# A change to a kernel

A Trainium2 kernel in Tile. Each change is traced through the code before it is run; then its result is given, and at the end why.

## The inputs

From the reference program:

~~~python
D_MODEL = 1024
BATCH = 1
SEQ = 1024
DEPTH = 2
N_A = DEPTH // 2
N_B = DEPTH - N_A
CHUNK = 128
D_GATE = D_MODEL
N_GROUPS = 8
GROUP_DIM = D_GATE // N_GROUPS
N_HEADS = 8
HEAD_DIM = 64
V_DIM = 2 * HEAD_DIM
QK_WIDTH = N_HEADS * 2 * HEAD_DIM
V_WIDTH = N_HEADS * V_DIM
Q_BLOCK = 128
D_FF = int(math.ceil(8 * D_MODEL / 3 / 256) * 256)
EPS = 1e-6
kernel_name = "yoco_gmlp_diffattn_alibi_swiglu"
_drawn_inputs = setup_inputs
def setup_inputs(seed: int = 0) -> dict:
    key = jax.random.key(seed)
    ks = jax.random.split(key, 20)
    f32 = jnp.float32
    def w(k, shape, fan_in):
        return jax.random.normal(k, shape, f32) * (fan_in ** -0.5)
    def gain(k, shape):
        return 1.0 + 0.05 * jax.random.normal(k, shape, f32)
    return {
        "x": jax.random.normal(ks[0], (BATCH, SEQ, D_MODEL), f32),
        "a_norm": gain(ks[1], (N_A, D_MODEL)),
        "a_w_in": w(ks[2], (N_A, D_MODEL, 2 * D_GATE), D_MODEL),
        "a_v_norm": gain(ks[3], (N_A, D_GATE)),
        "a_w_sp": w(ks[4], (N_A, N_GROUPS, CHUNK, CHUNK), CHUNK),
        "a_b_sp": 1.0 + 0.1 * jax.random.normal(ks[5], (N_A, N_GROUPS, CHUNK), f32),
        "a_w_out": w(ks[6], (N_A, D_GATE, D_MODEL), D_GATE),
        "ffn_norm": gain(ks[7], (DEPTH, D_MODEL)),
        "ffn_w_gu": w(ks[8], (DEPTH, D_MODEL, 2 * D_FF), D_MODEL),
        "ffn_w_down": w(ks[9], (DEPTH, D_FF, D_MODEL), D_FF),
        "kv_norm": gain(ks[10], (D_MODEL,)),
        "kv_w": w(ks[11], (D_MODEL, QK_WIDTH + V_WIDTH), D_MODEL),
        "b_norm": gain(ks[12], (N_B, D_MODEL)),
        "b_w_q": w(ks[13], (N_B, D_MODEL, QK_WIDTH), D_MODEL),
        "b_lambda": 0.1 * jax.random.normal(ks[14], (N_B, 4, HEAD_DIM), f32),
        "b_subln": gain(ks[15], (N_B, V_DIM)),
        "b_w_o": w(ks[16], (N_B, V_WIDTH, D_MODEL), V_WIDTH),
        "final_norm": gain(ks[17], (D_MODEL,)),
    }
def setup_inputs(seed=0):
    import zlib
    import numpy as np
    out = dict(_drawn_inputs(seed))
    spreads = {}
    factors = {'b_norm': 2.912}
    for name, (base, spread) in spreads.items():
        noise = np.random.default_rng([zlib.crc32(name.encode()), seed]).standard_normal(out[name].shape)
        drawn = base * np.exp(spread * noise) if base else spread * noise
        out[name] = __import__('jax').numpy.asarray(drawn.astype(out[name].dtype))
    for name, factor in factors.items():
        out[name] = (out[name] * factor).astype(out[name].dtype)
    return out
~~~

## The kernel

This version passes the check below. Parts that the changes do not touch are left out, as marked.

~~~python
import math
from contextlib import ExitStack
import concourse.bass as bass
import concourse.tile as tile
from concourse import mybir
from concourse.masks import make_identity
from concourse._compat import with_exitstack
F32 = mybir.dt.float32
F32R = mybir.dt.float32r
BF16 = mybir.dt.bfloat16
AF = mybir.ActivationFunctionType
ALU = mybir.AluOpType
PSUM = bass.MemoryType.PSUM
P = 128
D = 1024
S = 1024
KD = D // P
NT = S // P
FF = 2816
NF = FF // P
H = 8
EPS = 1e-6
BIG = 3.0e38
MANUAL = {mybir.EngineType.PE}
LAM_INIT = 0.8 - 0.6 * math.exp(-0.3 * 1)
@with_exitstack
def trunk(ctx, tc, out, x, a_norm, w_in, gv, w_spT, b_sp, w_out, ffn_norm, w_gu, w_down,
          kv_norm, w_k, w_v, b_norm, w_q, b_lambda, b_subln, w_o, final_norm):
    nc = tc.nc
    V, A, G, T = nc.vector, nc.scalar, nc.gpsimd, nc.tensor
    def pool(stack, name, bufs=1, **kw):
        return stack.enter_context(tc.tile_pool(name=name, bufs=bufs, reuse_waits="tile", **kw))
    def right(stack, name, bufs=1):
        return pool(stack, name, bufs, side="right")
    const = ctx.enter_context(tc.tile_pool(name="const", bufs=1))
    sm = pool(ctx, "small", 4)
    xs = pool(ctx, "xs", 8)
    ident = const.tile([P, P], F32, name="ident")
    make_identity(nc, ident)
    mhalf = const.tile([P, 1], F32, name="mhalf")
    V.memset(mhalf, -0.5)
    junk = const.tile([P, D], BF16, name="junk")
    def col(ap, n, name):
        t = const.tile([P, n], F32, name=name)
        G.dma_start(out=t, in_=ap)
        return t
    def bcast(p, ap, name, n=D, **kw):
        t = p.tile([P, n], F32, name=name, **kw)
        G.dma_start(out=t, in_=ap.partition_broadcast(P))
        return t
    def new_x(src=None):
        ts = []
        for t in range(NT):
            ts.append(xs.tile([P, D], F32, name="x", tag="xs"))
            if src is not None:
                nc.sync.dma_start(out=ts[t], in_=src[t])
        return ts
    def rstd_of(ss, scale, name):
        m = sm.tile([P, 1], F32, name=name + "_m", tag="s_m")
        V.tensor_scalar(m, ss, scale, EPS, ALU.mult, ALU.add)
        r = sm.tile([P, 1], F32, name=name + "_r", tag="s_r")
        G.tensor_tensor(r, m, mhalf, op=ALU.pow)
        return r
    def rms(xt, hn, gain):
        ss = sm.tile([P, 1], F32, name="ss", tag="s_ss")
        A.activation(junk, xt, AF.Square, accum_out=ss)
        r = rstd_of(ss, 1.0 / D, "rms")
        if gain is None:
            V.tensor_scalar(hn, xt, r, None, ALU.mult)
        else:
            V.scalar_tensor_tensor(hn, xt, r, gain, ALU.mult, ALU.mult)
    def split(hi, lo, src):
        A.copy(hi, src)
        V.tensor_tensor(lo, src, hi.bitcast(F32), op=ALU.subtract)
    def transpose4(trp, src):
        ps = trp.tile([P, 4, P], F32, name="tr")
        for k in range(4):
            T.transpose(ps[:, k], src[:, k * P:(k + 1) * P], ident)
        return ps
    def split_T(trp, src, hi, lo, t):
        c = slice((t % 4) * P, (t % 4) * P + P)
        for j in range(2):
            ps = transpose4(trp, src[:, j * 512:j * 512 + 512])
            split(hi[:, 4 * j:4 * j + 4, c], lo[:, 4 * j:4 * j + 4, c], ps)
    def new_hT(hp):
        hi, lo = [], []
        for h in range(2):
            hi.append(hp.tile([P, KD, 512], F32R, name="hT_hi", tag="hT"))
            lo.append(hp.tile([P, KD, 512], F32R, name="hT_lo", tag="hT"))
        return hi, lo
    class Pieces:
        def __init__(self, raw_pool, raw_tag, w_pools, pattern):
            self.raw, self.raw_tag, self.w, self.pattern, self.n = raw_pool, raw_tag, w_pools, pattern, 0
        def __call__(self, ap, gain=None):
            raw = self.raw.tile([P, 1024], F32, name="raw", tag=self.raw_tag)
            nc.sync.dma_start(out=raw, in_=ap)
            if gain is not None:
                v = raw.rearrange("p (k c) -> p k c", k=gain.shape[1])
                G.tensor_tensor(v, v, gain, op=ALU.mult)
            p = self.w[self.pattern[self.n % len(self.pattern)]]
            self.n += 1
            hi = p.tile([P, 1024], F32R, name="w_hi")
            lo = p.tile([P, 1024], F32R, name="w_lo")
            split(hi, lo, raw)
            return hi, lo
    def mm3(ps, terms):
        n = len(terms)
        for i, ((ah, al), (bh, bl)) in enumerate(terms):
            T.matmul(ps, ah, bh, start=(i == 0), stop=False)
            T.matmul(ps, ah, bl, start=False, stop=False)
            T.matmul(ps, al, bh, start=False, stop=(i == n - 1))
    def proj_rows(mmp, hT, get_piece, ncb, post):
        hi, lo = hT
        for cb in range(ncb):
            ws = [get_piece(cb, kp) for kp in range(4)]
            for t in range(NT):
                h, c = t // 4, slice((t % 4) * P, (t % 4) * P + P)
                ps = mmp.tile([P, 512], F32, name="mm")
                terms = []
                for k in range(KD):
                    wh, wl = ws[k // 2]
                    cs = slice((k % 2) * 512, (k % 2) * 512 + 512)
                    terms.append(((hi[h][:, k, c], lo[h][:, k, c]), (wh[:, cs], wl[:, cs])))
                mm3(ps, terms)
                post(cb, t, ps)
    x_v = x.rearrange("(t p) d -> t p d", p=P)
    out_v = out.rearrange("(t p) d -> t p d", p=P)
    xscr = [tc.dram_tile([NT, P, D], F32, name=f"xscr{i}") for i in range(4)]
    ascr = [tc.dram_tile([NF, P, S], F32, name=f"ascr{i}") for i in range(2)]
    vscr = tc.dram_tile([H, P, NT, 2 * P], F32R, name="vscr")
    oscr = tc.dram_tile([2, P, H, S], F32R, name="oscr")
    def ffn_up(xt, layer, ascr, xscr):
        with ExitStack() as st:
            b_t4 = pool(st, f"gT4{layer}")
            op = pool(st, f"gs{layer}", 2)
            sp = pool(st, f"gS{layer}")
            raw1 = pool(st, f"graw1{layer}")
            w1 = pool(st, f"gw1{layer}", 2)
            raw0 = pool(st, f"graw0{layer}")
            b_11 = pool(st, f"gB11{layer}")
            b_21 = pool(st, f"gB21{layer}")
            gp = pool(st, f"ggain{layer}")
            b_t3 = right(st, f"gT3{layer}")
            b_22 = right(st, f"gB22{layer}")
            b_t2 = right(st, f"gT2{layer}")
            b_t1 = right(st, f"gT1{layer}")
            mmp = pool(st, f"gmm{layer}", 2, space=PSUM)
            trp = pool(st, f"gtr{layer}", 2, space=PSUM)
            hi, lo = {}, {}
            for n, p in (("B11", b_11), ("B21", b_21), ("T1", b_t1), ("T2", b_t2), ("B22", b_22), ("T3", b_t3), ("T4", b_t4)):
                hi[n] = p.tile([P, 4, 512], F32R, name=n + "h")
                lo[n] = p.tile([P, 4, 512], F32R, name=n + "l")
            gb = bcast(gp, ffn_norm[layer], "gb")
            def put(n, t, src):
                c = slice((t % 4) * P, (t % 4) * P + P)
                split(hi[n][:, :, c], lo[n][:, :, c], transpose4(trp, src))
            left, rest = slice(0, 512), slice(512, 1024)
            for t in range(NT):
                nc.sync.dma_start(out=xscr[t], in_=xt[t])
                rms(xt[t], xt[t], gb)
                if t < 4:
                    put("B11", t, xt[t][:, left])
                    put("B21", t, xt[t][:, rest])
                else:
                    p = xt[t - 4]
                    V.tensor_tensor(p[:, left], xt[t][:, left], p[:, left], op=ALU.subtract)
                    put("T1", t, p[:, left])
                    V.tensor_tensor(p[:, left], xt[t][:, rest], p[:, left], op=ALU.subtract)
                    put("T2", t, p[:, left])
            n_w, n_raw = [0], [0]
            def weight(src):
                i = n_w[0]
                n_w[0] += 1
                if i < 8 or i % 7 < 2:
                    w = w1.tile([P, 2, 4, P], F32R, name="wg")
                else:
                    w = xs.tile([P, 2, 4, P], F32R, name="wg", tag="xs")
                split(w[:, 0], w[:, 1], src)
                return w
            def product(ps, w, b, start):
                for k in range(4):
                    T.matmul(ps, w[:, 0, k], hi[b][:, k], start=start and k == 0, stop=False, skip_group_check=not start)
                    T.matmul(ps, w[:, 0, k], lo[b][:, k], start=False, stop=False, skip_group_check=not start)
                    T.matmul(ps, w[:, 1, k], hi[b][:, k], start=False, stop=k == 3, skip_group_check=not start)
            def unit(j, gu, res):
                raw = (raw1 if n_raw[0] % 2 else raw0).tile([P, 2, 2, 4, P], F32, name="graw")
                n_raw[0] += 1
                nc.sync.dma_start(out=raw.rearrange("p a b k c -> p (a b k c)"), in_=w_gu[layer, j, gu])
                a11, a12, a21, a22 = raw[:, 0, 0], raw[:, 0, 1], raw[:, 1, 0], raw[:, 1, 1]
                s = {n: sp.tile([P, 4, P], F32, name=n) for n in ("S1", "S2", "S3", "S4")}
                G.tensor_tensor(s["S1"], a21, a22, op=ALU.add)
                G.tensor_tensor(s["S2"], s["S1"], a11, op=ALU.subtract)
                G.tensor_tensor(s["S4"], a12, s["S2"], op=ALU.subtract)
                G.tensor_tensor(s["S3"], a11, a21, op=ALU.subtract)
                X = mmp.tile([P, 512], F32, name="X")
                Y = mmp.tile([P, 512], F32, name="Y")
                Z = mmp.tile([P, 512], F32, name="Z")
                def snap(name, src):
                    r = op.tile([P, 512], F32, name=f"{name}{gu}", bufs=2 - gu)
                    A.copy(r, src)
                    return r
# ... lines 202 to 209 left out
                yield
                product(X, weight(s["S3"]), "T3", False)
                V.tensor_tensor(c22, c22, X, op=ALU.add)
                product(Z, weight(s["S4"]), "B22", False)
                V.tensor_tensor(c12, c12, Z, op=ALU.add)
                product(X, weight(a22), "T4", False)
                res += [c11, c12, X, c22]
            def gate(g):
                c11, c12, X, c22 = g
                c21 = op.tile([P, 512], F32, name="c210")
                for c in (c11, c22, c12):
                    A.activation(c, c, AF.Silu)
                A.activation(c21, X, AF.Silu)
                return c11, c12, c21, c22
            def finish(j, g, u):
                c11, c12, c21, c22 = g
                d11, d12, X, d22 = u
                for c, d, ch, h in ((c11, d11, j, 0), (c22, d22, j + NF // 2, 1), (c12, d12, j, 1), (c21, X, j + NF // 2, 0)):
                    V.tensor_tensor(c, c, d, op=ALU.mult)
                    nc.sync.dma_start(out=ascr[ch, :, h * 512:h * 512 + 512], in_=c)
            g, u = [], []
            first = [unit(0, 0, g), unit(0, 1, u)]
            for f in first:
                next(f)
            for t in range(4, NT):
                p = xt[t - 4]
                put("B22", t, xt[t][:, rest])
                G.tensor_tensor(xt[t][:, left], xt[t][:, rest], xt[t][:, left], op=ALU.subtract)
                put("T3", t, xt[t][:, left])
                G.tensor_tensor(p[:, rest], p[:, rest], p[:, left], op=ALU.subtract)
                put("T4", t, p[:, rest])
            for _ in first[0]:
                pass
            gg = gate(g)
            for _ in first[1]:
                pass
            finish(0, gg, u)
# ... lines 247 to 254 left out
    def ffn_down(layer, ascr, xscr, finish):
        with ExitStack() as st:
            d23 = right(st, f"d23{layer}", 2)
            cp = right(st, f"comb{layer}", 5)
            d01 = right(st, f"d01{layer}", 2)
            dz = right(st, f"dz{layer}", 1)
            psp = [pool(st, f"dps{i}{layer}", 1, space=PSUM) for i in range(2)]
            step_of = [0]
            half = NF // 2
            def load(js):
                rs = []
                for _ in js:
                    p = (d01, d01, d23, d23, dz)[step_of[0] % 5]
                    step_of[0] += 1
                    rs.append(p.tile([P, 10, 512], F32, name="draw"))
                for part in range(2):
                    for r, j in zip(rs, js):
                        c, b = j + part * half, 4 * part
                        nc.sync.dma_start(out=r[:, b:b + 4:2], in_=ascr[c].rearrange("p (h c) -> p h c", h=2))
                        nc.sync.dma_start(out=r[:, b + 1:b + 4:2], in_=w_down[layer, c].rearrange("p (h c) -> p h c", h=2))
                return rs
            def sums(r, which):
                A11, B11, A21, B12, A12, B21, A22, B22, S, T1 = (r[:, i] for i in range(10))
                if which == 0:
                    V.tensor_tensor(S, A21, A22, op=ALU.add)
                    V.tensor_tensor(T1, B12, B11, op=ALU.subtract)
                    G.tensor_tensor(A21, A11, A21, op=ALU.subtract)
                    G.tensor_tensor(B12, B22, B12, op=ALU.subtract)
                elif which == 1:
                    V.tensor_tensor(A11, S, A11, op=ALU.subtract)
                    V.tensor_tensor(B11, B22, T1, op=ALU.subtract)
                elif which == 2:
                    V.tensor_tensor(S, A12, A11, op=ALU.subtract)
                else:
                    G.tensor_tensor(B22, B21, B11, op=ALU.subtract)
            def product(ps, rs, pair, a_first, start, tile_outer=False):
                n = len(rs)
                ops = []
                for r in rs:
                    h = cp.tile([P, 2, 512], F32R, name="ch")
                    l = cp.tile([P, 2, 512], F32R, name="cl")
                    A.copy(h, r[:, pair:pair + 2])
                    V.tensor_tensor(l, r[:, pair:pair + 2], h.bitcast(F32), op=ALU.subtract)
                    ops.append((h, l))
                a, b = (0, 1) if a_first else (1, 0)
                order = [(i, m) for i in range(n) for m in range(4)]
                if tile_outer:
                    order = [(i, m) for m in range(4) for i in range(n)]
                for i, m in order:
# ... lines 304 to 307 left out
                    T.matmul(ps[m], l[:, a, c], h[:, b], start=False, stop=i == n - 1, skip_group_check=not start)
            def add(ps, half, cb):
                for m in range(4):
                    d = xt[half * 4 + m][:, cb * 512:cb * 512 + 512]
                    V.tensor_tensor(d, d, ps[m], op=ALU.add)
            four = lambda p: [p.tile([P, 512], F32, name=f"d{m}") for m in range(4)]
            xt = None
            j0 = 0
            for g, n in enumerate((2, 3, 3, 3)):
# ... lines 317 to 322 left out
                X = four(px)
                product(X, rs, 0, True, True)
                add(X, 0, 0)
                Z = four(pz)
# ... lines 327 to 340 left out
                Y = four(pz)
# ... lines 342 to 348 left out
                product(X, rs, 6, True, False, tile_outer=last)
                add(X, 1, 0)
                if last:
                    for t in range(4, 8):
                        finish(xt, t)
            return xt
    with ExitStack() as front:
        hp = right(front, "hT0", 4)
        mmp = pool(front, "mm0", 4, space=PSUM)
        trp = pool(front, "tr0", 2, space=PSUM)
        hT = new_hT(hp)
        uz = ([], [])
        with ExitStack() as st:
            gp = pool(st, "gmlp")
            tp = pool(st, "gtmp", 2)
            wp = [pool(st, "w0", 6)]
            rawp = pool(st, "raw0", 3)
            scp = pool(st, "sc0", 2, space=PSUM)
            piece = Pieces(rawp, "raw", wp, (0,))
            gb = bcast(gp, a_norm, "gb_a")
            for t in range(NT):
                xt = tp.tile([P, D], F32, name="x_in")
                nc.sync.dma_start(out=xt, in_=x_v[t])
                hn = tp.tile([P, D], F32, name="hn")
                rms(xt, hn, gb)
                split_T(trp, hn, hT[0][t // 4], hT[1][t // 4], t)
            gvb = bcast(gp, gv, "gvb")
            bsp = col(b_sp, H, "bsp")
            wsp_raw = rawp.tile([P, 1024], F32, name="raw")
            nc.sync.dma_start(out=wsp_raw, in_=w_spT)
            for g in range(H):
                gs = slice(g * P, g * P + P)
                G.affine_select(out=wsp_raw[:, gs], in_=wsp_raw[:, gs], pattern=[[1, P]],
                                compare_op=ALU.is_ge, fill=0.0, base=0, channel_multiplier=-1)
            sp_h = gp.tile([P, 1024], F32R, name="sp_h")
            sp_l = gp.tile([P, 1024], F32R, name="sp_l")
            split(sp_h, sp_l, wsp_raw)
            e = new_x()
            def spatial(h):
                for g in range(H):
                    gs = slice(g * P, g * P + P)
                    vh = tp.tile([P, 4, P], F32R, name="vh")
                    vl = tp.tile([P, 4, P], F32R, name="vl")
                    for j in range(4):
                        split(vh[:, j], vl[:, j], e[4 * h + j][:, gs])
                    ps = scp.tile([P, 512], F32, name="sc")
                    mm3(ps, [((sp_h[:, gs], sp_l[:, gs]),
                              (vh.rearrange("p j c -> p (j c)"), vl.rearrange("p j c -> p (j c)")))])
                    for j in range(4):
                        A.activation(e[4 * h + j][:, gs], ps[:, j * P:(j + 1) * P], AF.Identity, bias=bsp[:, g:g + 1])
            def post_in(cb, t, ps):
                cs = slice((cb % 2) * 512, (cb % 2) * 512 + 512)
                if cb < 2:
                    A.activation(e[t][:, cs], ps, AF.Gelu_apprx_tanh)
                    if cb == 1:
                        st6 = sm.tile([P, 2, 6], F32, name="st6")
                        for j in range(2):
                            V.bn_stats(st6[:, j], e[t][:, j * 512:(j + 1) * 512])
                        mv = sm.tile([P, 2], F32, name="mv")
                        V.bn_aggr(mv, st6)
                        r = rstd_of(mv[:, 1:2], 1.0, "ln")
                        V.tensor_scalar(e[t], e[t], mv[:, 0:1], r, ALU.subtract, ALU.mult)
                        G.tensor_tensor(e[t], e[t], gvb, op=ALU.mult)
                        if t % 4 == 3:
                            spatial(t // 4)
                else:
                    u = tp.tile([P, 512], F32, name="u")
                    A.activation(u, ps, AF.Gelu_apprx_tanh)
                    V.tensor_tensor(e[t][:, cs], e[t][:, cs], u, op=ALU.mult)
                    if cb == 3 and t % 4 == 3:
                        for n in range(2):
                            uz[n].append(hp.tile([P, KD, 512], F32R, name=f"uz{n}", tag="hT"))
                        for tt in range(t - 3, t + 1):
                            split_T(trp, e[tt], uz[0][tt // 4], uz[1][tt // 4], tt)
            in_order = (2, 3, 0, 1)
            proj_rows(mmp, hT, lambda cb, kp: piece(w_in[in_order[cb], kp]), 4, post_in)
        def add_to(xt):
            def post(cb, t, ps):
                cs = slice(cb * 512, cb * 512 + 512)
                V.tensor_tensor(xt[t][:, cs], xt[t][:, cs], ps, op=ALU.add)
            return post
        with ExitStack() as st:
            wp = [pool(st, "w1", 6)]
            piece = Pieces(pool(st, "raw1", 2), "raw", wp, (0,))
            xt = new_x(x_v)
            proj_rows(mmp, uz, lambda cb, kp: piece(w_out[cb, kp]), 2, add_to(xt))
    ffn_up(xt, 0, ascr[0], xscr[0])
    xt = ffn_down(0, ascr[0], xscr[0], lambda xt, t: None)
    with ExitStack() as mid:
        hp = right(mid, "hT1", 4)
        kvg = col(kv_norm, KD, "kvg")
        bg = col(b_norm, KD, "bg")
        with ExitStack() as att:
            mmp = pool(att, "mm1", 2, space=PSUM)
            trp = pool(att, "tr1", 2, space=PSUM)
            scp = pool(att, "sc1", 3, space=PSUM)
            po_p = pool(att, "po", 1, space=PSUM)
            xn = new_hT(hp)
            with ExitStack() as st:
                tp = pool(st, "kvtmp", 2)
                piece = Pieces(pool(st, "rawv", 3), "raw", [pool(st, "wv", 6)], (0,))
                for t in range(NT):
                    nc.sync.dma_start(out=xscr[1][t], in_=xt[t])
                    rms(xt[t], xt[t], None)
                    split_T(trp, xt[t], xn[0][t // 4], xn[1][t // 4], t)
                def post_v(cb, t, ps):
                    vt = tp.tile([P, 4, 2, P], F32R, name="vt")
                    split(vt[:, :, 0], vt[:, :, 1], ps.rearrange("p (h c) -> p h c", c=P))
                    for j in range(4):
                        G.dma_start(out=vscr[cb * 4 + j, :, t, :], in_=vt[:, j].rearrange("p a c -> p (a c)"))
                proj_rows(mmp, xn, lambda cb, kp: piece(w_v[cb, kp], kvg[:, 2 * kp:2 * kp + 2].unsqueeze(2).broadcast_to([P, 2, 512])),
                          2, post_v)
            wq_p = pool(att, "wqk", 3)
            kp_ = pool(att, "k", 2)
            qp = pool(att, "q", 2)
            ep = pool(att, "e", 2)
            atp = pool(att, "aT", 4)
            op = pool(att, "o", 2)
            piece = Pieces(xs, "xs", [wq_p], (0,))
            lam4 = ep.tile([P, 512], F32, name="E00", bufs=2)
            G.dma_start(out=lam4[:, :256], in_=b_lambda.partition_broadcast(P))
            ls = const.tile([P, 2], F32, name="ls")
            for j in range(2):
                V.tensor_tensor_reduce(out=lam4[:, 256:320], in0=lam4[:, j * 128:j * 128 + 64], in1=lam4[:, j * 128 + 64:j * 128 + 128],
                                       scale=1.0, scalar=0.0, op0=ALU.mult, op1=ALU.add, accum_out=ls[:, j:j + 1])
            le = const.tile([P, 2], F32, name="le")
            A.activation(le, ls, AF.Exp)
            nlam = const.tile([P, 1], F32, name="nlam")
            V.tensor_tensor(nlam, le[:, 1:2], le[:, 0:1], op=ALU.subtract)
            V.tensor_scalar(nlam, nlam, -LAM_INIT, None, ALU.add)
            sub = col(b_subln, 1, "sub")
            subg = const.tile([P, 1], F32, name="subg")
            V.tensor_scalar(subg, sub, 1.0 - LAM_INIT, None, ALU.mult)
            def proj_stream():
                for h in range(H):
                    K = [kp_.tile([P, S], F32R, name=f"K{m}") for m in range(2)]
                    Vt = kp_.tile([P, NT, 2 * P], F32R, name="Vt")
                    nc.gpsimd.dma_start(out=Vt, in_=vscr[h])
                    Q = []
                    heads.append((K, Vt, Q))
                    for part in range(4):
                        half = part % 2
                        hs = slice(half * 512, half * 512 + 512)
                        wh, wl = get_w(h, part // 2)
                        ps = mmp.tile([P, 512], F32, name="mm")
                        for k in range(KD):
                            ks = slice(k * P, (k + 1) * P)
                            T.matmul(ps, wh[:, ks], xn[0][half][:, k], start=(k == 0), stop=False)
                            T.matmul(ps, wh[:, ks], xn[1][half][:, k], start=False, stop=False)
                            T.matmul(ps, wl[:, ks], xn[0][half][:, k], start=False, stop=(k == KD - 1))
                            if k < KD - 1:
                                yield
                        q = [qp.tile([P, 2, 512], F32R, name=f"Q{m}") for m in range(2)] if part > 1 else None
                        for m in range(2):
                            own, oth = slice(m * 64, m * 64 + 64), slice(64 - m * 64, 128 - m * 64)
                            if part < 2:
                                A.copy(K[m][own, hs], ps[own])
                                V.tensor_tensor(K[m][oth, hs], ps[own], K[m][own, hs].bitcast(F32), op=ALU.subtract)
                            else:
                                A.activation(q[m][own, 0], ps[own], AF.Copy, scale=0.125)
                                V.scalar_tensor_tensor(q[m][own, 1], ps[own], 0.125, q[m][own, 0].bitcast(F32), ALU.mult, ALU.subtract)
                                nc.gpsimd.dma_start(out=q[m][oth], in_=q[m][own])
                        if part > 1:
                            Q.append(q)
                        yield
            heads, weights = [], {}
            def get_w(h, kind):
                if h < H and (h, kind) not in weights:
                    src, g = ((w_k, kvg), (w_q, bg))[kind]
                    weights[h, kind] = piece(src[h], g.unsqueeze(2).broadcast_to([P, KD, P]))
                return weights.get((h, kind))
            biases = []
            for h in range(H):
                biases.append(None)
            def bias_of(h):
                if biases[h] is None:
                    bias = xs.tile([P, S], F32, name="bias", tag="xs")
                    if h == 0:
                        G.iota(bias, pattern=[[1, S]], base=P - S, channel_multiplier=-1, allow_small_or_imprecise_dtypes=True)
                        G.affine_select(out=bias[:, S - P:], in_=bias[:, S - P:], pattern=[[-1, P]], compare_op=ALU.is_ge,
                                        fill=-BIG, base=0, channel_multiplier=1)
                        G.tensor_scalar(bias, bias, 0.5, None, ALU.mult)
                    else:
                        G.tensor_scalar(bias, biases[h - 1], 0.5, None, ALU.mult)
                    biases[h] = bias
                return biases[h]
            class Block:
                shared = {}
                def __init__(self, h, qb):
                    self.h, self.qb, self.half, self.qq = h, qb, qb // 4, qb % 4
                    self.L = (qb + 1) * P
                    self.E = [None, None]
                    if self.qq == 0:
                        Block.shared[h, self.half] = (op.tile([P, 4, P], F32, name="on"), sm.tile([P, 4], F32, name="s0"),
                                                      sm.tile([P, 4], F32, name="so"))
                    self.on4, self.s0, self.so = Block.shared[h, self.half]
                def scores(self, m):
                    K, _, Q = heads[self.h]
# ... lines 547 to 555 left out
                    if m == 0:
                        self.s1 = sm.tile([P, 1], F32, name="s1", tag="s_s1")
                    acc = self.s1 if m else self.s0[:, qq:qq + 1]
                    if self.half:
                        Em = xs.tile([P, S], F32, name="E", tag="xs")
                    else:
                        Em = ep.tile([P, 512], F32, name=f"E{m}0")
                    nm = None
                    for a, b in cuts:
                        n = max(b - a, 256)
                        ps = scp.tile([P, 512], F32, name="sc")
                        T.matmul(ps[:, :n], Q[self.half][m][:, 0, qs], K[m][:, a:a + n], start=True, stop=False)
                        T.matmul(ps[:, :n], Q[self.half][m][:, 1, qs], K[m][:, a:a + n], start=False, stop=True)
                        nm2 = sm.tile([P, 1], F32, name="nm", tag="s_nm")
# ... lines 570 to 575 left out
                def combine(self):
                    L, qq, E = self.L, self.qq, self.E
                    cc = sm.tile([P, 1], F32, name="cc", tag="s_cc")
                    V.reciprocal(self.s1, self.s1)
                    V.scalar_tensor_tensor(cc, self.s0[:, qq:qq + 1], nlam, self.s1, ALU.mult, ALU.mult)
                    V.scalar_tensor_tensor(E[0][:, :L], E[1][:, :L], cc, E[0][:, :L], ALU.mult, ALU.add)
                def transposes(self):
                    self.aT = []
                    nblk = self.qb + 1
                    for j in range(0, nblk, 4):
                        nb = min(4, nblk - j)
                        ps = trp.tile([P, 512], F32, name="tr")
                        for k in range(nb):
                            T.transpose(ps[:, k * P:(k + 1) * P], self.E[0][:, (j + k) * P:(j + k + 1) * P], ident)
                        ah = atp.tile([P, 512], F32R, name="aT_hi")
                        al = atp.tile([P, 512], F32R, name="aT_lo")
# ... lines 592 to 595 left out
                def values(self):
                    Vt = heads[self.h][1]
                    po = po_p.tile([P, 512], F32, name="po")
# ... lines 599 to 607 left out
                    oj = op.tile([P, P], F32, name="oj", bufs=1)
                    A.activation(oj, on, AF.Square, accum_out=self.so[:, self.qq:self.qq + 1])
                def norm(self):
                    on4, s0, so = self.on4, self.s0, self.so
                    e2 = sm.tile([P, 4], F32, name="e2")
                    V.scalar_tensor_tensor(e2, s0, EPS, s0, ALU.mult, ALU.mult)
                    V.scalar_tensor_tensor(e2, so, 1.0 / P, e2, ALU.mult, ALU.add)
                    r = sm.tile([P, 4], F32, name="r4")
                    G.tensor_tensor(r, e2, mhalf.broadcast_to([P, 4]), op=ALU.pow)
                    for qq in range(4):
                        A.activation(on4[:, qq], on4[:, qq], AF.Copy, scale=r[:, qq:qq + 1])
                def output(self, direct=None):
                    oT = trp.tile([P, 512], F32, name="tr")
                    for qq in range(4):
                        T.transpose(oT[:, qq * P:(qq + 1) * P], self.on4[:, qq], ident)
                    hs = slice(self.half * 512, self.half * 512 + 512)
                    if self.h == H - 1:
                        oh, ol = o_b[0][:, 3, hs], o_b[1][:, 3, hs]
                    else:
                        oh = op.tile([P, 512], F32R, name="oh", bufs=1)
                        ol = op.tile([P, 512], F32R, name="ol", bufs=1)
                    A.activation(oh, oT, AF.Copy, scale=subg)
                    V.scalar_tensor_tensor(ol, oT, subg, oh.bitcast(F32), ALU.mult, ALU.subtract)
                    if self.h < H - 1:
                        G.dma_start(out=oscr[0, :, self.h, hs], in_=oh)
                        G.dma_start(out=oscr[1, :, self.h, hs], in_=ol)
            o_a, o_b = [], []
            def out_terms(o, ws, t):
                c = slice(t * P, t * P + P)
                r = []
                for hh in range(4):
                    wh, wl = ws[hh // 2]
                    cs = slice((hh % 2) * 512, (hh % 2) * 512 + 512)
                    r.append(((o[0][:, hh, c], o[1][:, hh, c]), (wh[:, cs], wl[:, cs])))
                return r
            def out_stream():
                xa = [kp_.tile([P, 2, 512], F32, name=f"xa{m}", tag=f"K{m}") for m in range(2)]
                n = 0
                for cb in range(2):
                    cs = slice(cb * 512, cb * 512 + 512)
                    for t in range(NT):
# ... lines 649 to 651 left out
                        ps = mmp.tile([P, 512], F32, name="mm")
                        for i, ((ah, al), (bh, bl)) in enumerate(out_terms(o_a, wo_a[cb], t)):
# ... lines 654 to 656 left out
                            if i < 3:
                                yield
                        V.tensor_tensor(xb, xb, ps, op=ALU.add)
                        nc.sync.dma_start(out=xscr[2][t, :, cs], in_=xb)
                        yield
            wo_a = [[], []]
            stream = proj_stream()
            tail = out_stream()
            def fill(n, h):
                for _ in range(n):
                    next(tail if h == H - 1 else stream, None)
            per_slot = (2, 3, 3, 4, 4, 5, 6, 5)
            tail_slot = (6, 6, 7, 8, 8, 9, 10, 10)
            with tc.manual_schedule(engines=MANUAL):
                get_w(0, 0), get_w(0, 1)
                get_w(1, 0)
                fill(36, 0)
                blocks = [(h, qb) for h in range(H) for qb in range(NT)]
                cur = Block(*blocks[0])
                cur.scores(0)
                cur.scores(1)
                cur.combine()
                todo = []
                prev = None
                for i, (h, qb) in enumerate(blocks):
                    if (h, qb) == (H - 1, 0):
                        for n in range(2):
                            o_a.append(hp.tile([P, 4, S], F32R, name=f"oa{n}", tag="hT"))
                            G.dma_start(out=o_a[n], in_=oscr[n, :, 0:4])
                        for n in range(2):
                            o_b.append(hp.tile([P, 4, S], F32R, name=f"ob{n}", tag="hT"))
                        wo_a[0] = [piece(w_o[0, kp]) for kp in range(2)]
                    if (h, qb) == (H - 1, 3):
                        for n in range(2):
                            G.dma_start(out=o_b[n][:, 0:3], in_=oscr[n, :, 4:7])
                        wo_a[1] = [piece(w_o[1, kp]) for kp in range(2)]
                    n = (tail_slot if h == H - 1 else per_slot)[qb]
                    nxt = Block(*blocks[i + 1]) if i + 1 < len(blocks) else None
                    if nxt:
                        nxt.scores(0)
                    fill(n // 2, h)
                    if prev:
                        prev.values()
                        if prev.qq == 3:
                            prev.norm()
                            todo.append((i + 2, prev))
                    if nxt:
                        nxt.scores(1)
# ... lines 705 to 714 left out
                    prev, cur = cur, nxt
                prev.values()
                prev.norm()
                for _, b in todo:
                    b.output()
                prev.output()
        with ExitStack() as st:
            mmp = pool(st, "mm2", 4, space=PSUM)
            piece = Pieces(pool(st, "raw2", 2), "raw", [pool(st, "w2", 6)], (0,))
            xt = new_x(xscr[2])
            for cb in range(2):
                cs = slice(cb * 512, cb * 512 + 512)
                ws = [piece(w_o[cb, kp]) for kp in (2, 3)]
                for t in range(NT):
                    ps = mmp.tile([P, 512], F32, name="mm")
                    mm3(ps, out_terms(o_b, ws, t))
                    V.tensor_tensor(xt[t][:, cs], xt[t][:, cs], ps, op=ALU.add)
    ffn_up(xt, 1, ascr[1], xscr[3])
    fin = pool(ctx, "fin", 2)
    fg = bcast(fin, final_norm, "fg", bufs=1)
    def finish(xt, t):
        y = fin.tile([P, D], F32, name="y")
        rms(xt[t], y, fg)
        nc.sync.dma_start(out=out_v[t], in_=y)
    ffn_down(1, ascr[1], xscr[3], finish)
def _layout(i):
    import numpy as np
    def rows(w):
        n = w.shape[1] // 512
        return w.reshape(4, 2, P, n, 512).transpose(3, 0, 2, 1, 4).reshape(n, 4, P, 1024)
    def cols(w):
        n = w.shape[1] // P
        return w.reshape(KD, P, n, P).transpose(2, 1, 0, 3).reshape(n, P, 1024)
# ... lines 748 to 761 left out
def kernel(**inputs):
    import concourse.bacc as bacc
    from concourse.bass_utils import run_bass_kernel_spmd
    arrays = _layout(inputs)
    nc = bacc.Bacc("TRN2", target_bir_lowering=False, num_devices=1)
    aps = {n: nc.dram_tensor("in_" + n, a.shape, mybir.dt.from_np(a.dtype), kind="ExternalInput").ap()
           for n, a in arrays.items()}
    out = nc.dram_tensor("out_y", (S, D), F32, kind="ExternalOutput").ap()
    with tile.TileContext(nc, schedule_with_timeline_sim=True) as tc:
        trunk(tc, out, **aps)
    r = run_bass_kernel_spmd(nc, [{"in_" + n: a for n, a in arrays.items()}], core_ids=[0])
    return r.results[0]["out_y"].reshape(1, S, D)
~~~

## The check

Each version is built for the chip and then run in the instruction-level simulator with its race detector on. The run must end, and the outputs must be finite and agree with the reference within bounds. A version can fail by a data race, a semaphore race, a deadlock, NaN or inf, wrong values, a read of memory that it has not written, or a refusal by the build. The simulator fills memory that was never written with NaN and refuses most reads of bytes that still belong to an earlier tile. Tile gives a tile its slot at its first write; tiles of one tag take their slots in the order in which the code first writes them, while other ready work may be reordered; a deadlock over slots is found when the kernel is built.

## Change 1, to the kernel above

~~~diff
--- before.py
+++ after.py
@@ -21,6 +21,7 @@
 H = 8
 EPS = 1e-6
 BIG = 3.0e38
+AHEAD = 700
 MANUAL = {mybir.EngineType.PE}
 LAM_INIT = 0.8 - 0.6 * math.exp(-0.3 * 1)
 @with_exitstack
@@ -42,11 +43,11 @@
     junk = const.tile([P, D], BF16, name="junk")
     def col(ap, n, name):
         t = const.tile([P, n], F32, name=name)
-        G.dma_start(out=t, in_=ap)
+        nc.sync.dma_start(out=t, in_=ap)
         return t
     def bcast(p, ap, name, n=D, **kw):
         t = p.tile([P, n], F32, name=name, **kw)
-        G.dma_start(out=t, in_=ap.partition_broadcast(P))
+        nc.sync.dma_start(out=t, in_=ap.partition_broadcast(P))
         return t
     def new_x(src=None):
         ts = []
@@ -82,17 +83,19 @@
         for j in range(2):
             ps = transpose4(trp, src[:, j * 512:j * 512 + 512])
             split(hi[:, 4 * j:4 * j + 4, c], lo[:, 4 * j:4 * j + 4, c], ps)
-    def new_hT(hp):
+    def new_hT(*pools):
         hi, lo = [], []
         for h in range(2):
+            hp = pools[h % len(pools)]
             hi.append(hp.tile([P, KD, 512], F32R, name="hT_hi", tag="hT"))
             lo.append(hp.tile([P, KD, 512], F32R, name="hT_lo", tag="hT"))
         return hi, lo
     class Pieces:
         def __init__(self, raw_pool, raw_tag, w_pools, pattern):
             self.raw, self.raw_tag, self.w, self.pattern, self.n = raw_pool, raw_tag, w_pools, pattern, 0
-        def __call__(self, ap, gain=None):
-            raw = self.raw.tile([P, 1024], F32, name="raw", tag=self.raw_tag)
+        def __call__(self, ap, gain=None, raw=None):
+            if raw is None:
+                raw = self.raw.tile([P, 1024], F32, name="raw", tag=self.raw_tag)
             nc.sync.dma_start(out=raw, in_=ap)
             if gain is not None:
                 v = raw.rearrange("p (k c) -> p k c", k=gain.shape[1])
@@ -131,15 +134,15 @@
     oscr = tc.dram_tile([2, P, H, S], F32R, name="oscr")
     def ffn_up(xt, layer, ascr, xscr):
         with ExitStack() as st:
+            w1 = pool(st, f"gw1{layer}", 2)
+            gp = pool(st, f"ggain{layer}")
             b_t4 = pool(st, f"gT4{layer}")
             op = pool(st, f"gs{layer}", 2)
             sp = pool(st, f"gS{layer}")
             raw1 = pool(st, f"graw1{layer}")
-            w1 = pool(st, f"gw1{layer}", 2)
             raw0 = pool(st, f"graw0{layer}")
             b_11 = pool(st, f"gB11{layer}")
             b_21 = pool(st, f"gB21{layer}")
-            gp = pool(st, f"ggain{layer}")
             b_t3 = right(st, f"gT3{layer}")
             b_22 = right(st, f"gB22{layer}")
             b_t2 = right(st, f"gT2{layer}")
@@ -155,18 +158,19 @@
                 c = slice((t % 4) * P, (t % 4) * P + P)
                 split(hi[n][:, :, c], lo[n][:, :, c], transpose4(trp, src))
             left, rest = slice(0, 512), slice(512, 1024)
-            for t in range(NT):
-                nc.sync.dma_start(out=xscr[t], in_=xt[t])
-                rms(xt[t], xt[t], gb)
-                if t < 4:
-                    put("B11", t, xt[t][:, left])
-                    put("B21", t, xt[t][:, rest])
-                else:
-                    p = xt[t - 4]
-                    V.tensor_tensor(p[:, left], xt[t][:, left], p[:, left], op=ALU.subtract)
-                    put("T1", t, p[:, left])
-                    V.tensor_tensor(p[:, left], xt[t][:, rest], p[:, left], op=ALU.subtract)
-                    put("T2", t, p[:, left])
+            with tc.high_priority(offset=AHEAD):
+                for t in range(NT):
+                    nc.sync.dma_start(out=xscr[t], in_=xt[t])
+                    rms(xt[t], xt[t], gb)
+                    if t < 4:
+                        put("B11", t, xt[t][:, left])
+                        put("B21", t, xt[t][:, rest])
+                    else:
+                        p = xt[t - 4]
+                        V.tensor_tensor(p[:, left], xt[t][:, left], p[:, left], op=ALU.subtract)
+                        put("T1", t, p[:, left])
+                        V.tensor_tensor(p[:, left], xt[t][:, rest], p[:, left], op=ALU.subtract)
+                        put("T2", t, p[:, left])
             n_w, n_raw = [0], [0]
             def weight(src):
                 i = n_w[0]
@@ -233,11 +237,12 @@
                 next(f)
             for t in range(4, NT):
                 p = xt[t - 4]
+                G.tensor_tensor(xt[t][:, left], xt[t][:, rest], xt[t][:, left], op=ALU.subtract)
+                G.tensor_tensor(p[:, rest], p[:, rest], p[:, left], op=ALU.subtract)
+            for t in range(4, NT):
+                put("T3", t, xt[t][:, left])
                 put("B22", t, xt[t][:, rest])
-                G.tensor_tensor(xt[t][:, left], xt[t][:, rest], xt[t][:, left], op=ALU.subtract)
-                put("T3", t, xt[t][:, left])
-                G.tensor_tensor(p[:, rest], p[:, rest], p[:, left], op=ALU.subtract)
-                put("T4", t, p[:, rest])
+                put("T4", t, xt[t - 4][:, rest])
             for _ in first[0]:
                 pass
             gg = gate(g)
@@ -264,7 +269,7 @@
             def load(js):
                 rs = []
                 for _ in js:
-                    p = (d01, d01, d23, d23, dz)[step_of[0] % 5]
+                    p = (d01, d01, d23, d23, dz, d01, d01, dz, d23, d23, d01)[step_of[0]]
                     step_of[0] += 1
                     rs.append(p.tile([P, 10, 512], F32, name="draw"))
                 for part in range(2):
@@ -276,7 +281,7 @@
             def sums(r, which):
                 A11, B11, A21, B12, A12, B21, A22, B22, S, T1 = (r[:, i] for i in range(10))
                 if which == 0:
-                    V.tensor_tensor(S, A21, A22, op=ALU.add)
+                    G.tensor_tensor(S, A21, A22, op=ALU.add)
                     V.tensor_tensor(T1, B12, B11, op=ALU.subtract)
                     G.tensor_tensor(A21, A11, A21, op=ALU.subtract)
                     G.tensor_tensor(B12, B22, B12, op=ALU.subtract)
@@ -367,7 +372,7 @@
             piece = Pieces(rawp, "raw", wp, (0,))
             gb = bcast(gp, a_norm, "gb_a")
             for t in range(NT):
-                xt = tp.tile([P, D], F32, name="x_in")
+                xt = xs.tile([P, D], F32, name="x_in", tag="xs")
                 nc.sync.dma_start(out=xt, in_=x_v[t])
                 hn = tp.tile([P, D], F32, name="hn")
                 rms(xt, hn, gb)
@@ -428,14 +433,15 @@
                 V.tensor_tensor(xt[t][:, cs], xt[t][:, cs], ps, op=ALU.add)
             return post
         with ExitStack() as st:
-            wp = [pool(st, "w1", 6)]
-            piece = Pieces(pool(st, "raw1", 2), "raw", wp, (0,))
+            wp = [pool(st, "wa", 2), pool(st, "wb", 4)]
+            piece = Pieces(pool(st, "raw1", 2), "raw", wp, (0, 0, 1, 1, 1, 1, 1, 1))
             xt = new_x(x_v)
             proj_rows(mmp, uz, lambda cb, kp: piece(w_out[cb, kp]), 2, add_to(xt))
     ffn_up(xt, 0, ascr[0], xscr[0])
     xt = ffn_down(0, ascr[0], xscr[0], lambda xt, t: None)
     with ExitStack() as mid:
-        hp = right(mid, "hT1", 4)
+        hp = (pool(mid, "hTa", 2), right(mid, "hTb", 2))
+        wq_p = pool(mid, "wqk", 3)
         kvg = col(kv_norm, KD, "kvg")
         bg = col(b_norm, KD, "bg")
         with ExitStack() as att:
@@ -443,7 +449,7 @@
             trp = pool(att, "tr1", 2, space=PSUM)
             scp = pool(att, "sc1", 3, space=PSUM)
             po_p = pool(att, "po", 1, space=PSUM)
-            xn = new_hT(hp)
+            xn = new_hT(*hp)
             with ExitStack() as st:
                 tp = pool(st, "kvtmp", 2)
                 piece = Pieces(pool(st, "rawv", 3), "raw", [pool(st, "wv", 6)], (0,))
@@ -458,7 +464,6 @@
                         G.dma_start(out=vscr[cb * 4 + j, :, t, :], in_=vt[:, j].rearrange("p a c -> p (a c)"))
                 proj_rows(mmp, xn, lambda cb, kp: piece(w_v[cb, kp], kvg[:, 2 * kp:2 * kp + 2].unsqueeze(2).broadcast_to([P, 2, 512])),
                           2, post_v)
-            wq_p = pool(att, "wqk", 3)
             kp_ = pool(att, "k", 2)
             qp = pool(att, "q", 2)
             ep = pool(att, "e", 2)
@@ -507,7 +512,11 @@
                             else:
                                 A.activation(q[m][own, 0], ps[own], AF.Copy, scale=0.125)
                                 V.scalar_tensor_tensor(q[m][own, 1], ps[own], 0.125, q[m][own, 0].bitcast(F32), ALU.mult, ALU.subtract)
-                                nc.gpsimd.dma_start(out=q[m][oth], in_=q[m][own])
+                                if h < H - 1:
+                                    G.dma_start(out=q[m][oth], in_=q[m][own])
+                                else:
+                                    A.activation(q[m][oth, 0], ps[own], AF.Copy, scale=0.125)
+                                    V.scalar_tensor_tensor(q[m][oth, 1], ps[own], 0.125, q[m][own, 0].bitcast(F32), ALU.mult, ALU.subtract)
                         if part > 1:
                             Q.append(q)
                         yield
@@ -681,10 +690,11 @@
                 for i, (h, qb) in enumerate(blocks):
                     if (h, qb) == (H - 1, 0):
                         for n in range(2):
-                            o_a.append(hp.tile([P, 4, S], F32R, name=f"oa{n}", tag="hT"))
-                            G.dma_start(out=o_a[n], in_=oscr[n, :, 0:4])
+                            o_a.append(hp[0].tile([P, 4, S], F32R, name=f"oa{n}", tag="hT"))
+                        for n in range(8):
+                            G.dma_start(out=o_a[n % 2][:, n // 2], in_=oscr[n % 2, :, n // 2])
                         for n in range(2):
-                            o_b.append(hp.tile([P, 4, S], F32R, name=f"ob{n}", tag="hT"))
+                            o_b.append(hp[1].tile([P, 4, S], F32R, name=f"ob{n}", tag="hT"))
                         wo_a[0] = [piece(w_o[0, kp]) for kp in range(2)]
                     if (h, qb) == (H - 1, 3):
                         for n in range(2):
@@ -718,13 +728,15 @@
                 for _, b in todo:
                     b.output()
                 prev.output()
-        with ExitStack() as st:
-            mmp = pool(st, "mm2", 4, space=PSUM)
-            piece = Pieces(pool(st, "raw2", 2), "raw", [pool(st, "w2", 6)], (0,))
-            xt = new_x(xscr[2])
+            xt = new_x()
             for cb in range(2):
                 cs = slice(cb * 512, cb * 512 + 512)
-                ws = [piece(w_o[cb, kp]) for kp in (2, 3)]
+                for t in range(NT):
+                    nc.sync.dma_start(out=xt[t][:, cs], in_=xscr[2][t, :, cs])
+            for cb in range(2):
+                cs = slice(cb * 512, cb * 512 + 512)
+                raw = kp_.tile([P, 2, 1024], F32, name="wo_raw", tag="Vt")
+                ws = [piece(w_o[cb, kp + 2], raw=raw[:, kp]) for kp in range(2)]
                 for t in range(NT):
                     ps = mmp.tile([P, 512], F32, name="mm")
                     mm3(ps, out_terms(o_b, ws, t))
~~~

### Trace

1. Hunks, in order.
 - `AHEAD = 700`; `col` and `bcast` issue on `nc.sync` instead of `G`.
 - `new_hT(*pools)` alternates pools under tag `hT`; `Pieces.__call__` takes an optional `raw`.
 - `ffn_up`: pools `w1` and `gp` move to the bottom of the left stack; the first loop sits under `tc.high_priority`; the late subtractions come before the `put` calls.
 - `ffn_down`: a list of 11 pools replaces `% 5`; `S` moves to `G`.
 - Front: `x_in` goes to tag `xs`; `w_out` pieces use `wa` (2) and `wb` (4).
 - Mid: `hp` becomes a left/right pair; `wq_p` opens in `mid`.
 - Head 7 builds the other half of Q with compute instead of a DMA.
 - `o_a` loads split in 8; `o_b` uses `hp[1]`.
 - The last output projection moves into `att`, with `wo_raw` under tag `Vt` and `xt` filled by half rows.

2. Sync loads. Do these need the GpSimd queue? `col` and `bcast` tiles are F32 and the APs are plain copies or a step-0 source. The Trainium skill's DMA page ties only casting and accumulation to GpSimd, and lets a source repeat. Whether `_layout` yields F32 lies in omitted lines, but those lines are unchanged and every other sync load into F32 tiles uses the same arrays. Rows are at most 1024 elements, far from 65,535 descriptors.

3. `hp` as a tuple. Which lines still call `hp.tile`? `post_in` does, but it runs inside `front`, before `hp = (pool(...), right(...))`, while `hp` is still one pool. In `mid`, h=0 puts `xn[0][0]` and `xn[1][0]` in `hTa`, and h=1 puts `xn[0][1]` and `xn[1][1]` in `hTb`: two tiles in two slots each. `o_a` and `o_b` are `[P, 4, S]`, 16384 B, the size of `[P, KD, 512]`. They need `xn` finished. The stream has 8·4·8 = 256 yields; 36 + 7·32 = 260 calls come before head 7, so every projection is written first. No slot cycle follows.

4. `o_a` loads. n = 0: `o_a[0][:, 0]` from `oscr[0, :, 0]`. n = 3: `o_a[1][:, 1]`. n = 7: `o_a[1][:, 3]`. All eight (array, head) pairs are covered, and heads 0 to 3 were output well before head 7. `o_b[:, 0:3]` still comes from `oscr`, and head 7 writes index 3 directly. Complete.

5. Space. During attention 64 KiB of hT and 24 KiB of wqk existed before as well, so there is no growth. In the value phase wqk is new: hT 64, wqk 24, xs 32, kvtmp 8, rawv 12, wv 48, total 188 KiB, plus about 5 KiB of const and small tiles, against about 208 usable. Front loses 8 KiB of `x_in`; `wa` + `wb` equals the old six. `ffn_up` only reorders.

6. Head 7's Q. Previously `q[oth]` was a byte copy of `q[own]`: slot 0 the rounded value, slot 1 the remainder. Now `q[m][oth, 0]` is `0.125*ps[own]` rounded to the same F32R, and `q[m][oth, 1]` is `0.125*ps[own] - q[m][own, 0]`. For m = 0, own is 0:64 and oth 64:128; m = 1 reverses them. Is crossing partitions legal here? The K branch, `V.tensor_tensor(K[m][oth, hs], ps[own], K[m][own, hs]...)`, has the same form, with one PSUM and one SBUF input, so the two-SBUF-input quadrant hazard does not arise. Values agree, and the dependency on `q[own, 0]` is a tracked read.

7. `ffn_up` subtractions. For t = 4, p = `xt[0]`: `xt[4].left = rest - left`, then `p.rest -= p.left`. Does any `put` need the old contents? T1 and T2 read `p.left`, which is not altered; B21 read `p.rest` earlier in code and the write follows as a WAR; B22 reads `xt[t].rest`, never altered. T3 reads the new left and T4 the new rest. Trips 5 to 7 touch other tiles. The generators consume T3, B22 and T4 only after these puts, at `for _ in first[0]`. Values are unchanged.

8. Priority and pool order. Could raised priority start work on memory still in use? `rms` and `put` use `tr`, the band tiles and the small tags; Tile's tracked RAW, WAR and slot releases still bind, and tag order is kept. The first loop needs `xt` and `gb`, produced by earlier code; nothing earlier needs its results. Weights i = 0..7 use `w1`; the first xs weight, i = 9, takes a slot of an old `xt`, whose last reads are all written before it. No wait points backwards.

9. `ffn_down` list. Loads number 2+3+3+3 = 11, indices 0..10, so none runs past the end. Groups: d01,d01; d23,d23,dz; d01,d01,dz; d23,d23,d01. No group holds more than its pool's bufs. Group 2 waits on a group-1 tile (dz; formerly d23), and group 3 on a group-2 d01, as formerly. The placement of `load` calls is partly omitted, but the group-to-group dependencies are the same. `S` on `G` reads and writes SBUF F32, and the later `A21` overwrite is ordered after its read.

10. Front tiles. Eight `x_in` tiles fill the eight xs slots; each is released after `rms`. `e` then reuses them. `w_out` pieces 0,1 go to `wa`; 2,3,4,5 to `wb`; 6,7 wait for slots of 2,3, released by cb = 0 matmuls that come first.

11. Final projection. `new_x()` will hold all eight xs slots through the adds; does the weight load then need xs? No: `raw=raw[:, kp]` bypasses `self.raw.tile`. `wo_raw` is 2·1024·4 = 8192 B, equal to `Vt`'s 8·256·4. Its two instances wait for heads 6 and 7, whose `values` calls precede it. Each half is DMA-written before `split` reads it. `wq_p` has three slots per tag, and each cb holds two; cb = 1 waits on cb = 0's matmuls, whose `mm` banks are emptied by the adds.
 The tail makes 2·8·4 = 64 yields and the slots sum to 64, so each `xscr[2][t, :, cs]` store is written before its reload. Each `xt` half is loaded before its add, and both before `ffn_up`. E and bias tiles end before `xt` needs their slots. `prev.output()` fills the last of `o_b` first.

12. Weighing. No certain fault emerges. The riskiest new access is `wo_raw` on `Vt` while `xt` owns every xs slot; `if raw is None` closes the possible deadlock. The remaining doubt lies in raised priority across pool changes and in omitted lines. The forecast is a pass.

Verdict before the run: it passes the check (chance of passing: 84 in 100).

### Result

The version passed the check.

## Why change 1 passed

A near version deadlocked:

~~~text
DeadlockException: Deadlock detected!
Tile raw_13003 (needed by I-13004, InstDMACopy from kernel.py::98) is waiting for a slot of tag 'xs' of pool 'xs' (bufs=8); all of that tag's slots are held by x_12979, x_12980, x_12981, x_12982, x_12983, x_12984, x_12985, x_12986.
Tile graw_13867 (needed by I-13868, InstDMACopy from kernel.py::191) is waiting for a slot of tag 'graw' (without tag= or offset=, a tile's tag is its name) of pool 'graw01' (bufs=1); all of that tag's slots are held by graw_13508.
[cut]
~~~

From that version to this one:

~~~diff
--- before.py
+++ after.py
@@ -94,6 +94,7 @@
         def __init__(self, raw_pool, raw_tag, w_pools, pattern):
             self.raw, self.raw_tag, self.w, self.pattern, self.n = raw_pool, raw_tag, w_pools, pattern, 0
-        def __call__(self, ap, gain=None):
-            raw = self.raw.tile([P, 1024], F32, name="raw", tag=self.raw_tag)
+        def __call__(self, ap, gain=None, raw=None):
+            if raw is None:
+                raw = self.raw.tile([P, 1024], F32, name="raw", tag=self.raw_tag)
             nc.sync.dma_start(out=raw, in_=ap)
             if gain is not None:
@@ -735,5 +736,6 @@
             for cb in range(2):
                 cs = slice(cb * 512, cb * 512 + 512)
-                ws = [piece(w_o[cb, kp]) for kp in (2, 3)]
+                raw = kp_.tile([P, 2, 1024], F32, name="wo_raw", tag="Vt")
+                ws = [piece(w_o[cb, kp + 2], raw=raw[:, kp]) for kp in range(2)]
                 for t in range(NT):
                     ps = mmp.tile([P, 512], F32, name="mm")
~~~

The result holds because the last projection's raw weights do not need an `xs` slot. `xt = new_x()` takes eight tiles of tag `xs`, a pool of 8, and the half-row DMAs write them. No slot comes free until the tiles' last readers finish, and the adds `V.tensor_tensor(xt[t][:, cs], xt[t][:, cs], ps, op=ALU.add)` come after matmuls that need the weights.

In the near version `piece` was still `Pieces(xs, "xs", [wq_p], (0,))`, so `raw` asked for a ninth slot. The message says so: raw_13003 waits on tag 'xs', held by x_12979 to x_12986. Those are eight tiles; sixteen loads fit between them and raw_13003, so it is likely the first weight of cb = 0. The graw_13867 wait in graw01 is likely downstream, since layer 1 reads `xt`.

This version passes `raw=raw[:, kp]`, and `if raw is None` skips the `xs` request. `wo_raw` takes tag `Vt`, whose two earlier holders, the values of heads 6 and 7, are read by `values` calls written earlier. Its 8192 bytes equal a `Vt` tile's. The deciding rule, that a tile waits until a slot of its tag is released, comes from the message.

The trace in hindsight. The forecast was right. Step 11 decided it: `xt` owns every `xs` slot and `raw=raw[:, kp]` bypasses `self.raw.tile`. Step 2 is false where it says that every other sync load into F32 tiles uses the same arrays: the loads from `ascr` and `xscr[2]` read scratch, and the arrays that `col` and `bcast` load went through `G` alone before; its conclusion stands, since the version was built and passed. Step 9 calls the placement of the `load` calls partly omitted, but none of those calls is printed. The other steps hold. Recounted: 256 projection yields against 36 + 7·32 = 260 calls; tail slots sum to 64 against 2·8·4 = 64 yields; 11 loads in `ffn_down`; 188 KiB in the value phase. Steps 3 and 11 assume the left-out second call to `fill` in each block, step 4 the left-out handling of `todo`, and steps 7 and 8 the left-out lines 202 to 209 of `unit`. The simulator pass settles step 12's doubt about raised priority for this build only; timing on a chip was not run.

To carry over. When a projection moves into a scope whose weight stager shares a tag with the output tiles, count the slots those tiles hold until the adds, and check that the staging buffer comes from another tag whose holders finish earlier.
